# A change to a kernel

A Trainium2 kernel in raw Bass. Each change is traced through the code before it is run; then its result is given, and at the end why.

## The inputs

From the reference program:

~~~python
D_MODEL = 1024
BATCH = 1
SEQ = 256
DEPTH = 2
DEC_BATCH = 8
DEC_SEQ = 1
PAST_LEN = 2048
PAGE_SIZE = 128
N_EVEN = (DEPTH + 1) // 2
N_ODD = DEPTH // 2
SSD_HEAD_DIM = 64
SSD_HEADS = 16
D_SSD = SSD_HEADS * SSD_HEAD_DIM
SSD_GROUPS = 4
SSD_HEADS_PER_GROUP = SSD_HEADS // SSD_GROUPS
SSD_STATE = 128
SSD_CONV = 4
SSD_CHUNK = 128
SSD_CONV_DIM = D_SSD + 2 * SSD_GROUPS * SSD_STATE
DT_MIN = 0.001
DT_MAX = 0.1
GMLP_CHUNK = 128
GMLP_GROUPS = 8
D_GMLP = D_MODEL
GMLP_GROUP_DIM = D_GMLP // GMLP_GROUPS
IN_DIM = D_SSD + SSD_CONV_DIM + SSD_HEADS + 2 * D_GMLP
MIX_DIM = D_SSD + D_GMLP
D_CONF = D_MODEL
CONF_KERNEL = 31
D_FF = 2816
N_EXPERTS = 8
TOP_K = 2
RMS_EPS = 1e-6
LN_EPS = 1e-5
kernel_name = "hybrid_ssd_gmlp_conformer_moe_step"
~~~

The reference program's inputs, by name, type and shape:

~~~text
x_prompt: float32 [1, 256, 1024]
x_sample: float32 [8, 1, 1024]
state_ssm: float32 [1, 8, 16, 64, 128]
state_ssd_conv: float32 [1, 8, 3, 2048]
state_conf_conv: float32 [1, 8, 30, 1024]
norm_mix_even: float32 [1, 1024]
w_in_even: float32 [1, 1024, 5136]
ssd_conv_w: float32 [1, 4, 2048]
ssd_conv_b: float32 [1, 2048]
ssd_dt_bias: float32 [1, 16]
ssd_a_log: float32 [1, 16]
ssd_d: float32 [1, 16]
ssd_norm: float32 [1, 1024]
gmlp_ln_g: float32 [1, 1024]
gmlp_ln_b: float32 [1, 1024]
gmlp_w_s: float32 [1, 8, 128, 128]
gmlp_b_s: float32 [1, 8, 128]
w_out_even: float32 [1, 2048, 1024]
norm_ffn_even: float32 [1, 1024]
ffn_w_gate: float32 [1, 1024, 2816]
ffn_w_up: float32 [1, 1024, 2816]
ffn_w_down: float32 [1, 2816, 1024]
norm_mix_odd: float32 [1, 1024]
conf_w1: float32 [1, 1024, 2048]
conf_b1: float32 [1, 2048]
conf_dw_w: float32 [1, 31, 1024]
conf_dw_b: float32 [1, 1024]
conf_ln_g: float32 [1, 1024]
conf_ln_b: float32 [1, 1024]
conf_w2: float32 [1, 1024, 1024]
conf_b2: float32 [1, 1024]
norm_ffn_odd: float32 [1, 1024]
moe_router: float32 [1, 1024, 8]
moe_w_gate: float32 [1, 8, 1024, 2816]
moe_w_up: float32 [1, 8, 1024, 2816]
moe_w_down: float32 [1, 8, 2816, 1024]
final_norm: float32 [1024]
~~~

## The kernel

This version passes the check below. Parts that the changes do not touch are left out, as marked.

~~~python
from contextlib import ExitStack
import concourse.bass as bass
from concourse import mybir
F32 = mybir.dt.float32
I32 = mybir.dt.int32
ALU = mybir.AluOpType
ACT = mybir.ActivationFunctionType
AX = mybir.AxisListType
P = 128
D = 1024
DC = D // P
TP = 256
TS = 8
T = TP + TS
BLK = 3
ROWS = (P, P, TS)
XBC = 16
HEADS = 16
HD = 64
GR = 4
NST = 128
FF = 2816
FC = FF // P
EXP = 8
FIRST_EXPERT = 0
SEQ_RANK = (0, 4, 1, 5, 2, 3, 6, 7)
SEQ_CAP = (96, 64, 128, 64, 96, 96, 64, 64)
REPS = {64: 1, 96: 2, 128: 2}
STATIC = 7
XROUNDS = 4
SCAT = DC // 2
PIECES = 18
RING_PIECES = 10
RING_UNITS = 34
QALL = 11 * P
HTK = (0, 2, 4, 1, 3, 5)
DBLK = ((0, 3), (3, 7), (7, 11))
THIRDS = len(DBLK)
WIDE = [P * (b1 - b0) for b0, b1 in DBLK]
UP_ORDER = (0, 4, 10)
DOWN_ORDER = (8, 14, 16)
PLACES = (0, 1, 2, 3, 4, 5, 6, 8, 7, 9) + tuple(range(RING_PIECES, PIECES))
def piece_table():
    units = [0] * PIECES
    for k, (b0, b1) in enumerate(DBLK):
        for n in list(range(UP_ORDER[k], UP_ORDER[k] + 4)) + [DOWN_ORDER[k], DOWN_ORDER[k] + 1]:
            units[n] = b1 - b0
    at, starts = 0, [0] * PIECES
    for n in PLACES:
        at = 0 if n == RING_PIECES else at
        starts[n] = at
        at += units[n]
        assert at <= RING_UNITS
    before = [range(RING_PIECES, PIECES) if n < RING_PIECES else range(RING_PIECES) for n in range(PIECES)]
    last = [max(m for m in before[n] if starts[m] < starts[n] + units[n] and starts[n] < starts[m] + units[m])
            for n in range(PIECES)]
    slots = list(range(RING_PIECES))
    for n in range(RING_PIECES, PIECES):
        slots.append(min(m for m in range(RING_PIECES) if last[m] >= n and m not in slots[RING_PIECES:]))
        assert slots[n] <= last[n]
    return units, starts, last, slots
UNITS, STARTS, LAST_OVER, PIECE_SLOT = piece_table()
PIECE_OF = {}
for _k in range(THIRDS):
    for _j in range(4):
        PIECE_OF[UP_ORDER[_k] + _j] = (("gate", "up")[_j % 2], _k, _j // 2)
    for _r in range(2):
        PIECE_OF[DOWN_ORDER[_k] + _r] = ("down", _k, _r)
EARLY = (0, 8, 1, 5, 6, 2, 3, 4, 7, 9)
EARLY_WAIT = {0: ("cg", 7), 1: ("taps", 4), 5: ("taps", 6), 6: ("taps", 7), 2: ("w2", 3), 4: ("w2", 7), 7: ("ht", 5)}
SLOT_SEMS = ("w_slot0", "mw1", "w_slot1", "w_small0", "w_slot2", "w_slot3", "mw6", "w_small1", "mw8", "w_small2")
GATE_DONE = (3, 7, 13)
UP_DONE = (4, 8, 14)
KC = 31
PE_CHUNKS = (4, 5, 6, 7)
DVE_CHUNKS = (0, 1, 2, 3)
TAPS_BETWEEN = 15
MEANS_AFTER = ((), (0, 4), (1, 5), (6, 7, 2, 3))
TG = 8
CB = 32
REPL = TP + 4 * (TG - 1)
ITEMS = 1 + EXP * XROUNDS
LOADS = FF // 256
RMS_EPS = 1e-6
LN_EPS = 1e-5
NEG_BIG = -1e30
PARAMS = (("norm_mix_even", 8), ("ssd_conv_b", 16), ("ssd_norm", 8), ("gmlp_ln_g", 8), ("gmlp_ln_b", 8),
          ("norm_ffn_even", 8), ("norm_mix_odd", 8), ("conf_b1", 16), ("conf_dw_b", 8), ("conf_ln_g", 8),
          ("conf_ln_b", 8), ("conf_b2", 8), ("norm_ffn_odd", 8))
COL = {}
for _name, _n in PARAMS:
    COL[_name] = sum(n for _, n in PARAMS[:len(COL)])
PROWS = sum(n for _, n in PARAMS)
COL["ssd_conv_w"] = 128
COL["conf_dw_w"] = 256
def psum_tiles():
    out = []
    def add(name, *drained):
        out.append((name, drained))
    for i in range(6):
        add(("xT", i), ("xT_ready", i + 1))
    add("par", ("par_ready", 2))
    add("cols", ("cols_ready", 1))
    for i in range(2):
        add(("wsT", i), ("wsT_ready", i + 1))
    add("cbufT", ("cbuf_ready", 1))
    for c in range(XBC):
        add(("xbc", c), ("raw_ready", c + 1))
    add("dtp", ("dtp_ready", 1))
    for i in range(4):
        add(("crow", i), ("crow_ready", i + 1))
    add("dt", ("dt_raw", 2))
    for c in range(DC):
        add(("v", c), ("gv_ready", c + 1))
        if c == 1:
            for i in range(2):
                add(("sBC", i), ("sbc_ready", i + 1))
            add("dtT", ("dtT_ready", 1))
            add("dtrep", ("dtrep_ready", 1))
    for c in range(DC):
        add(("u", c), ("u_ready", c + 1))
    add("cs", ("cs_ready", 1))
    for i in range(4):
        add(("xtok", i), ("xdt_ready", i + 1))
    for q in range(2):
        add(("Btok", q), ("btok_ready", q + 1))
    for i in range(2):
        add(("vrow", i), ("vrow_ready", i + 1))
    for i in range(4):
        add(("vtok", i), ("vtok_ready", i + 1))
    for g in range(DC):
        add(("mx", g), ("gout_ready", 2 * g + 2))
    for i in range(2):
        add(("prevT", i), ("prevT_ready", i + 1))
    for i in range(9):
        if i < 8:
            add(("z", i), ("z_raw", i + 1))
            add(("cb", i), ("m_ready", i + 1))
            add(("cr", i), *((("seg_ready", 4 * i + 4),) + ((("ecs_ready", i - 3),) if i >= 4 else ())))
        if i >= 1:
            add(("y", i - 1), ("y_ready", 2 * i))
    for i in range(2):
        add(("fst", i), ("fst_ready", i + 1))
    for g in range(GR):
        add(("gn", g), ("gn_read", g + 1))
    for c in range(DC):
        add(("wo", c), ("res_ready", c + 1))
    for f in range(FC):
        add(("fg", f), ("fg_scaled", f + 1))
        add(("fu", f), ("fu_scaled", f + 1))
    add("wp", ("conv_prep", 1))
    for i in range(4):
        add(("cbT", i), ("ccb_ready", i + 1))
    for c in range(DC):
        add(("fd", c), ("res_ready", 8 + c + 1))
    for c in range(DC):
        add(("cv", c), ("ca_ready", c + 1))
        add(("cg", c), ("sg_ready", c + 1))
    for n, c in enumerate(PE_CHUNKS):
        add(("taps", c), ("cc_taps", n + 1))
    for i in range(2):
        add(("crw", i), ("crw_ready", i + 1))
    for c in range(DC):
        add(("w2", c), ("res_ready", 16 + c + 1))
    for i in range(3):
        add(("ht", i), ("htok_ready", i + 1))
        if i == 0:
            add("lg", ("lg_ready", 2))
    add("rtok", ("rtok_ready", 2))
    for i in range(3, 6):
        add(("ht", i), ("htok_ready", i + 1))
    add("pos", ("pos_ready", 2))
    return out
def bank_uses():
    at = [1, 1]
    out = []
    for s in range(EXP + 1):
        cap = SEQ_CAP[min(s, EXP - 1)]
        def use(*banks):
            got = tuple(at[b - 4] if b in banks else None for b in (4, 5))
            for b in banks:
                at[b - 4] += 1
            return got
        item = {"start": tuple(at)}
        item["selT"] = use(4, 5) if s and SEQ_CAP[s - 1] == 96 else use(4)
        item["T0"] = use(4) if cap == 64 else use(4, 5)
        if s:
            item["scat"] = use(4, 5)
            for _ in range(SCAT - 1):
                use(4, 5)
        item["T1"] = use(5) if cap == 64 else use(4, 5)
        item["T2"] = use(4) if cap == 64 else use(4, 5)
        item["gather"] = use(4, 5)
        out.append(item)
    return out
USES = bank_uses()
STEP4 = USES[EXP]["start"][0] - USES[EXP - 1]["start"][0]
STEP5 = USES[EXP]["start"][1] - USES[EXP - 1]["start"][1]
XMULS = THIRDS * REPS[SEQ_CAP[EXP - 1]]
MULS = [sum(THIRDS * REPS[SEQ_CAP[k]] for k in range(s)) for s in range(EXP + 1)]
MIDS = [sum(THIRDS * (SEQ_CAP[k] == 96) for k in range(s)) for s in range(EXP + 1)]
def build(nc, i, o):
    TILES = psum_tiles()
    NUM = {name: n for n, (name, _) in enumerate(TILES)}
    RING = 7
    ctx = ExitStack()
    with ctx:
        def sb(name, cols, dt=F32, parts=P):
            return ctx.enter_context(nc.sbuf_tensor(name, [parts, cols], dt))
        sems = {}
        def sem(name):
            if name not in sems:
                sems[name] = ctx.enter_context(nc.semaphore(name))
            return sems[name]
        for _, drained in TILES:
            for s, _ in drained:
                sem(s)
        both = sb("both", 32256 + 20800)
        big = both[:, 0:32256]
        ring = big[:, 0:24576]
        sBC = big[0:TS, 25600:26624]
        bstile = big[:, 26624:27648]
        XTt = big[:, 27648:29760]
        Ht = big[:, 29760:31872]
        upper = big[:, 31872:32000]
        supper = big[:, 32000:32128]
        negm = big[:, 32128:32256]
        XT = XTt[:, :].rearrange("p (c t) -> p c t", c=DC)
        H = Ht[:, :].rearrange("p (c t) -> p c t", c=DC)
# ... lines 230 to 239 left out
        def reg(at, n):
            return region[:, at:at + n]
# ... lines 242 to 248 left out
        GV = reg(8496, DC * T).rearrange("p (c t) -> p c t", c=DC)
# ... lines 250 to 267 left out
        Z = mix[:, 0:DC, :]
        U = mix[:, DC:XBC, :]
# ... lines 270 to 275 left out
        def scr(at, n):
            return ring[:, 12288 + at:12288 + at + n]
# ... lines 278 to 294 left out
        bcd = nc.dram_tensor("sample_rows", [TS, 1024], F32).ap()
        BCS = [BCr[:, :, 0:512], BCr[:, :, 512:1024], scr(0, 1024).rearrange("p (s n) -> p s n", s=2),
               big[:, 24576:25600].rearrange("p (s n) -> p s n", s=2)]
        BC_OF = (0, 1, 3, 2, 0, 1, 0, 3)
        BC_FREE = {4: 1, 5: 2, 6: 5, 7: 3}
        BC_ALL = [16 * BC_OF.count(n) for n in range(4)]
        BC_COUNT = [16 * (BC_OF[:k].count(BC_OF[k]) + 1) for k in range(TS)]
        HT = reg(0, FC * T).rearrange("p (f t) -> p f t", f=FC)
        NPE = len(PE_CHUNKS)
# ... lines 304 to 314 left out
        CC = reg(CA0 + 8240, DC * T).rearrange("p (c t) -> p c t", c=DC)
# ... lines 316 to 321 left out
        spread = [nc.dram_tensor(f"spread{n}", [P, REPL + 3], F32).ap() for n in range(NPE)]
# ... lines 323 to 338 left out
        L = rt[:, 0:24]
# ... lines 340 to 355 left out
        NT = EXP + EXP * XROUNDS + 2
# ... lines 357 to 373 left out
        LAST_BANK = ((1, 3), (0, 2), (7, 5))
# ... lines 375 to 381 left out
        hrows = nc.dram_tensor("hrows", [T, D], F32).ap()
        psum = [ctx.enter_context(nc.psum_tensor(f"ps{b}", [P, 512], F32)) for b in range(8)]
        STAT = psum[7]
        def tile(name):
            return psum[NUM[name] % RING]
        def filled(eng, name):
            eng.wait_ge(sem("psum_full"), NUM[name] + 1)
# ... lines 389 to 393 left out
        NSM = len(small_steps)
        NBIG = len(big_steps)
        LAST_TILE = [("xbc", 4 * k + 3) for k in range(4)] + [(x, 4 * k + 3) for x in "vuz" for k in range(2)]
# ... lines 397 to 400 left out
        DMAS = {"in": 1, "out": 1, "ffn": 2, "down": 1, "conf1": 2, "conf2": 1}
        STEP = {}
# ... lines 403 to 408 left out
        REP_SEMS = [(f"w_small{n}", arrived[f"w_small{n}"]) for n in range(3)] + [(f"copied{n}", BC_ALL[n]) for n in (2, 3)]
        for n in range(3):
            arrived[f"w_small{n}"] += 64
        PIECE_SEMS = [(name, arrived.get(name, 0)) for name in SLOT_SEMS]
        def piece_cols(at):
            return both[:, 1024 * STARTS[at]:1024 * (STARTS[at] + UNITS[at])]
# ... lines 415 to 418 left out
        def wview(step):
            n, slot, _, _ = STEP[step]
            return ring[:, 4096 * slot:4096 * (slot + 1)] if n < NSM else ring[:, 6144 * slot:6144 * (slot + 1)]
# ... lines 422 to 507 left out
            def weights_of(e):
                return {"gate": i["moe_w_gate"][0, e].rearrange("a (c p) n -> p (a c) n", p=P),
                        "up": i["moe_w_up"][0, e].rearrange("a (c p) n -> p (a c) n", p=P),
                        "down": i["moe_w_down"][0, e]}
            def load_piece(of, at):
                what, k, part = PIECE_OF[at]
                b0, b1 = DBLK[k]
                if what == "down":
                    dst = piece_cols(at).rearrange("p (b n) -> p b n", b=b1 - b0)
                    first = 256 * b0 + part * WIDE[k]
                    src = of[what][:, first:first + WIDE[k], :].rearrange("a (p b) n -> p (a b) n", p=P)
                else:
                    dst = piece_cols(at).rearrange("p (c n) -> p c n", c=4)
                    src = of[what][:, 4 * part:4 * part + 4, 256 * b0:256 * b0 + 2 * WIDE[k]]
                sp.dma_start(dst, src).then_inc(sem(PIECE_SEMS[PIECE_SLOT[at]][0]), 32)
# ... lines 523 to 533 left out
                    sp.wait_ge(sem("w_used"), LAST_OVER[at] + 1)
                    load_piece(of, at)
            def expert(e, seq):
                of = weights_of(bass.ds(e, 1))
                for at in range(PIECES):
                    if at >= RING_PIECES:
                        sp.wait_ge(sem("w_used"), seq * PIECES + (LAST_OVER[at] + 1))
                    else:
                        sp.wait_ge(sem("w_used"), seq * PIECES + (LAST_OVER[at] + 1 - PIECES))
                    load_piece(of, at)
            first_expert()
            sp.wait_ge(sem("ord_ready"), 1)
            def chosen(s):
                return sp.value_load(tint[0:1, s], min_val=0, max_val=EXP - 1)
# ... lines 548 to 563 left out
        def _(pool):
            g = nc.gpsimd
            order = [0]
            def then(ins):
                order[0] += 1
                ins.then_inc(sem("pool_step"), 1)
                pool.wait_ge(sem("pool_step"), order[0])
# ... lines 571 to 598 left out
            def load_state(b):
                pool.dma_start(st[:, b % 4], sdram[:, b]).then_inc(sem(f"st_loaded{b % 4}"), 16)
# ... lines 601 to 605 left out
            def decay(b):
                pool.wait_ge(sem(f"st_loaded{b % 4}"), 16 * (b // 4 + 1))
                s = st[:, b % 4]
                g.tensor_tensor(s, s, bc(drv[:, :, 8 + b], 2, [P, DC, NST]), ALU.mult).then_inc(sem("st_decayed"), 1)
# ... lines 610 to 632 left out
            for s in range(EXP):
                g.memset(seqr[:, s:s + 1], float(SEQ_RANK[s])).then_inc(sem("route_const"), 1)
                g.memset(capv[:, s:s + 1], float(SEQ_CAP[s])).then_inc(sem("route_const"), 1)
            g.iota(iota32, pattern=[[0, 4], [1, P // 4]], base=64, channel_multiplier=0,
                   allow_small_or_imprecise_dtypes=True).then_inc(sem("route_const"), 1)
# ... lines 638 to 652 left out
            def fetch_rows(s, t):
                cap = SEQ_CAP[min(s + 1, EXP - 1)]
                pool.wait_ge(sem("rows_known"), t + (s + 1))
                if s:
                    pool.wait_ge(sem("t_full5"), t * STEP5 + (USES[s - 1]["gather"][1] + 1))
                pool.sem_inc(sem("fetch_turn"), 1)
                pool.indirect_dma_start(
                    out=xrow[0:cap, :], out_offset=None, in_=hrows[:, :],
                    in_offset=bass.IndirectOffsetOnAxis(ap=rowidx[0:cap, 0:1], axis=0)).then_inc(sem("rows_loaded"), 16)
            pool.wait_ge(sem("crw_stored"), 32)
            pool.wait_ge(sem("hrows_stored"), 48)
            for s in range(STATIC):
                fetch_rows(s, 0)
            pool.wait_ge(sem("rounds_ready"), 1)
            items = pool.value_load(tint[0:1, 0:1], min_val=1, max_val=ITEMS)
            with pool.Fori(0, items) as t:
                fetch_rows(STATIC, t)
            for b in range(4):
                pool.wait_ge(sem(f"st_stored{b}"), 32)
# ... lines 672 to 676 left out
        def _(act):
# ... lines 678 to 682 left out
            def square(k, c, SQ):
                if k == 0:
                    act.wait_ge(sem("xT_ready"), 6)
                else:
                    act.wait_ge(sem("res_ready"), 8 * (k - 1) + c + 1)
                a.activation(SQ[:, c, :], (accT if k == 3 else XT)[:, c, :], ACT.Square).then_inc(sem("sq_ready"), 1)
            def load_root_table():
                a.activation(eps[:, 2:3], eps[:, 0:1], ACT.Sqrt)
            def root(name, e):
                act.wait_ge(sem("stat_full"), STATS.index(name) + 1)
                a.activation(rstd[:, :], STAT[:, 0:T], ACT.Sqrt, scale=1.0 / D, bias=eps[:, e:e + 1]).then_inc(
                    sem("stat_read"), 1)
# ... lines 695 to 736 left out
            def sample_bc(k):
                if k == 0:
                    act.wait_ge(sem("x_loaded"), 64)
                if k >= 4:
                    act.wait_ge(sem("sy_mul"), BC_FREE[k])
                act.dma_start(BCS[BC_OF[k]], bcd[k:k + 1, :].rearrange("a (s n) -> a s n", s=2).broadcast_to(
                    [P, 2, 512])).then_inc(sem(f"copied{BC_OF[k]}"), 16)
# ... lines 744 to 839 left out
            def replicate(n):
                c = PE_CHUNKS[n]
                act.wait_ge(sem("ca_ready"), c + 1)
                if n >= 2:
                    act.wait_ge(sem(REP_SEMS[n - 2][0]), REP_SEMS[n - 2][1] + 64)
                act.dma_start(spread[n], ca[:, c, 0:REPL + 3]).then_inc(sem(f"copied{n % 2}"), 16)
# ... lines 846 to 897 left out
            def moe_xg(cap, n4):
                act.wait_ge(sem("t_full4"), n4 + 1)
                a.activation(xg[:, 0:4, 0:cap], psum[4][:, 0:4 * cap].rearrange("p (c j) -> p c j", c=4),
                             ACT.Copy).then_inc(sem("t_free4"), 1)
            def moe_item(s, t):
                cap = SEQ_CAP[s]
                reps = REPS[cap]
                used = PIECES * s + t * PIECES
                def silu(k):
                    if cap == 96:
                        act.wait_ge(sem("mid_gate"), MIDS[s] + k + 1)
                    else:
                        act.wait_ge(sem("w_used"), used + GATE_DONE[k])
                    for r in range(reps):
                        n = MULS[s] + reps * k + r
                        if s == STATIC and not k:
                            act.wait_ge(sem("moe_mul"), t * XMULS + n)
                        elif n >= 2:
                            act.wait_ge(sem("moe_mul"), t * XMULS + (n - 1))
                        if cap == 96 and r:
                            act.wait_ge(sem("w_used"), used + UP_DONE[k])
                            ins = a.activation(sgm[n % 2][64:128, 0:WIDE[k]], psum[2 + k % 2][0:64, 0:WIDE[k]],
                                               ACT.Silu)
                        else:
                            ins = a.activation(sgm[n % 2][:, 0:WIDE[k]], psum[r if reps == 2 else k % 2][:, 0:WIDE[k]],
                                               ACT.Silu)
                        ins.then_inc(sem("moe_silu"), 1)
                def columns(k):
                    b0, b1 = DBLK[k]
                    n4, n5 = USES[s][f"T{k}"]
                    nb = b1 - b0
                    if n4 is not None:
                        act.wait_ge(sem("t_full4"), t * STEP4 + (n4 + 1))
                        src = psum[4][:, 0:P * nb]
                        if cap == P:
                            a.activation(hT128[:, b0:b1, 0, :], src.rearrange("p (b j) -> p b j", b=nb), ACT.Copy).then_inc(
                                sem("t_free4"), 1)
                        else:
                            a.activation(hTt[:, P * b0:P * b1], src, ACT.Copy).then_inc(sem("t_free4"), 1)
                    if n5 is not None:
                        act.wait_ge(sem("t_full5"), t * STEP5 + (n5 + 1))
                        src = psum[5][:, 0:P * nb]
                        if cap == 96:
                            a.activation(hTt[:, 1408 + 64 * b0:1408 + 64 * b1], psum[5][:, 0:64 * nb], ACT.Copy).then_inc(
                                sem("t_free5"), 1)
                        elif cap == P:
                            a.activation(hT128[:, b0:b1, 1, :], src.rearrange("p (b j) -> p b j", b=nb), ACT.Copy).then_inc(
                                sem("t_free5"), 1)
                        else:
                            a.activation(hTt[:, P * b0:P * b1], src, ACT.Copy).then_inc(sem("t_free5"), 1)
                for k in range(THIRDS):
                    silu(k)
                    columns(k)
                moe_xg(SEQ_CAP[min(s + 1, EXP - 1)], t * STEP4 + USES[s]["gather"][0])
                act.wait_ge(sem("w_used"), used + PIECES)
                n = 64 if cap == 64 else P
                a.activation(ysb[0:n, 0:512], psum[6][0:n, :], ACT.Copy).then_inc(sem("ysb_lo"), 1)
            moe_xg(SEQ_CAP[0], 0)
            act.wait_ge(sem("gate_diff"), 1)
            a.activation(gt12[:, 0:3], v12[:, 0:3], ACT.Exp).then_inc(sem("gate_exp"), 1)
            for s in range(STATIC):
                moe_item(s, 0)
            act.wait_ge(sem("rounds_ready"), 1)
            items = act.value_load(tint[0:1, 0:1], min_val=1, max_val=ITEMS)
            with act.Fori(0, items) as t:
                moe_item(STATIC, t)
            load_root_table()
            for k in range(BLK):
# ... lines 966 to 975 left out
        def _(dve):
            v = nc.vector
            order = [0]
            def then(ins):
                order[0] += 1
                ins.then_inc(sem("dve_step"), 1)
                dve.wait_ge(sem("dve_step"), order[0])
            def after(ins):
                order[0] += 1
                ins.then_inc(sem("dve_step"), 1)
            def reach():
                dve.wait_ge(sem("dve_step"), order[0])
            def col(name, c):
                return par[:, COL[name] + c:COL[name] + c + 1]
            def norm(k, gain):
                dve.wait_ge(sem("stat_read"), STATS.index(f"norm{k}") + 1)
                then(v.reciprocal(rstd[:, :], rstd[:, :]))
                for c in range(DC):
                    v.scalar_tensor_tensor(out=H[:, c, :], in0=XT[:, c, :], scalar=col(gain, c), in1=rstd[:, :],
                                           op0=ALU.mult, op1=ALU.mult).then_inc(sem("h_ready"), 1)
# ... lines 996 to 1059 left out
            def layer_norm_mean(name, src, dst_sem):
                dve.wait_ge(sem("stat_full"), STATS.index(name) + 1)
                v.tensor_scalar(muS[:, :], STAT[:, 0:T], 1.0 / D, None, ALU.mult).then_inc(sem("stat_read"), 1)
                dve.wait_ge(sem("stat_read"), STATS.index(name) + 1)
                for c in range(DC):
                    v.tensor_tensor(src[:, c, :], src[:, c, :], muS[:, :], ALU.subtract).then_inc(sem(dst_sem), 1)
            def layer_norm_rstd(name):
                dve.wait_ge(sem("stat_read"), STATS.index(name) + 1)
                then(v.reciprocal(rstd[:, :], rstd[:, :]))
# ... lines 1069 to 1080 left out
            def sample_in(k):
                dve.wait_ge(sem(f"copied{BC_OF[k]}"), BC_COUNT[k])
                v.tensor_tensor(
                    t2.rearrange("p (g r n) -> p g r n", g=GR, r=2),
                    bc(BCS[BC_OF[k]][:, 0].rearrange("p (g n) -> p g n", g=GR), 2, [P, GR, 2, NST]),
                    bc(sxd[:, :, k].rearrange("p (g r) -> p g r", r=2), 3, [P, GR, 2, NST]),
                    ALU.mult).then_inc(sem("t2_ready"), 1)
                dve.wait_ge(sem("t2_ready"), k + 1)
                dve.wait_ge(sem("st_decayed"), k + 1)
                now = st[:, k % 4]
                v.tensor_tensor(now, now, t2.rearrange("p (c n) -> p c n", c=DC), ALU.add).then_inc(sem("st_new"), 1)
            def sample_out(k):
                dve.wait_ge(sem("st_new"), k + 1)
                v.tensor_tensor(
                    t3.rearrange("p (g r n) -> p g r n", g=GR, r=2),
                    bc(BCS[BC_OF[k]][:, 1].rearrange("p (g n) -> p g n", g=GR), 2, [P, GR, 2, NST]),
                    st[:, k % 4].rearrange("p (g r) n -> p g r n", r=2), ALU.mult).then_inc(sem("sy_mul"), 1)
                dve.wait_ge(sem("sy_mul"), k + 1)
                then(v.tensor_reduce(sy[:, :, k], t3.rearrange("p (c n) -> p c n", c=DC), AX.X, ALU.add))
# ... lines 1100 to 1225 left out
            def inverse_root(k):
                dve.wait_ge(sem("stat_read"), STATS.index(f"norm{k}") + 1)
                then(v.reciprocal(rstd[:, :], rstd[:, :]))
            residual(0, "wo", gain="norm_ffn_even")
            inverse_root(1)
            def gated_up(f):
                filled(dve, ("fu", f))
                v.tensor_tensor(HT[:, f, :], tile(("fu", f))[:, 0:T], rstd[:, :], ALU.mult).then_inc(
                    sem("fu_scaled"), 1)
                dve.wait_ge(sem("fu_scaled"), f + 1)
                dve.wait_ge(sem("fg_ready"), f + 1)
                v.tensor_tensor(HT[:, f, :], HT[:, f, :], siluG[:, f % 2, :], ALU.mult).then_inc(sem("fh_ready"), 1)
# ... lines 1238 to 1274 left out
            def taps(limit):
                while limit and (chains or waiting):
                    while waiting and len(chains) < 2:
                        chains.append((waiting.pop(0), 0, 0))
                    chain = tap(chains.pop(0))
                    if chain[1] < KC:
                        chains.append(chain)
                    limit -= 1
# ... lines 1283 to 1357 left out
            def select(cap, at):
                for b in range(BLK):
                    ins = v.tensor_scalar(Sel[:, b, 0:cap], iota[:, 0:cap], at(b), None, ALU.is_equal)
                ins.then_inc(sem("sel_ready"), 1)
            select(SEQ_CAP[0], lambda b: pos0[:, b:b + 1])
            dve.wait_ge(sem("pos_ready"), 2)
            then(v.scalar_tensor_tensor(out=key, in0=cnt, scalar=8.0, in1=eidx, op0=ALU.mult, op1=ALU.subtract))
# ... lines 1365 to 1378 left out
            def moe_xg(cap, n5):
                dve.wait_ge(sem("t_full5"), n5 + 1)
                v.tensor_copy(xg[:, 4:8, 0:cap], psum[5][:, 0:4 * cap].rearrange("p (c j) -> p c j", c=4)).then_inc(
                    sem("t_free5"), 1)
            moe_xg(SEQ_CAP[0], 0)
            then(v.tensor_tensor(tmp24, L, m1, ALU.mult))
            then(v.tensor_reduce(v12[:, 3:6], k8(tmp24), AX.X, ALU.add))
# ... lines 1386 to 1395 left out
            for r in range(XROUNDS):
                after(v.tensor_scalar(nrf[:, 1 + r:2 + r], nrf[:, 0:1], float(SEQ_CAP[EXP - 1] * r), None,
                                      ALU.is_gt))
            reach()
# ... lines 1400 to 1414 left out
            for r in range(XROUNDS):
                after(v.scalar_tensor_tensor(out=ptab[:, :, EXP * (r + 1):EXP * (r + 2)], in0=k8(pm),
                                             scalar=-1000.0 - float(SEQ_CAP[EXP - 1] * r), in1=bc(capv, 1, [P, BLK, EXP]), op0=ALU.add,
                                             op1=ALU.subtract))
            reach()
            def rows_known(s, t):
                cap = SEQ_CAP[min(s + 1, EXP - 1)]
                if s:
                    dve.wait_ge(sem("rows_loaded"), t * 16 + 16 * s)
                v.tensor_copy(rowidx[0:cap, :], psum[4][0:cap, BLK * P:BLK * P + 1]).then_inc(sem("rows_known"), 1)
            def gates_turned(n4, n5=None, rows=None):
                dve.wait_ge(sem("t_full4"), n4 + 1)
                if rows:
                    rows_known(*rows)
                v.tensor_copy(SelGT[:, :], psum[4][:, 0:BLK * P]).then_inc(sem("t_free4"), 1)
                if n5 is not None:
                    dve.wait_ge(sem("t_full5"), n5 + 1)
                    v.tensor_copy(SelXT[:, :], psum[5][:, 0:BLK * P]).then_inc(sem("t_free5"), 1)
            def scattered(n4, n5):
                for b in range(SCAT):
                    lo, hi = accT[:, b, :], accT[:, SCAT + b, :]
                    dve.wait_ge(sem("t_full4"), n4 + (b + 1))
                    v.tensor_tensor(lo, lo, psum[4][:, 0:T], ALU.add).then_inc(sem("t_free4"), 1)
                    dve.wait_ge(sem("t_full5"), n5 + (b + 1))
                    v.tensor_tensor(hi, hi, psum[5][:, 0:T], ALU.add).then_inc(sem("t_free5"), 1)
            def moe_item(s, t):
                cap = SEQ_CAP[s]
                reps = REPS[cap]
                used = PIECES * s + t * PIECES
                def multiply(k):
                    b0, b1 = DBLK[k]
                    def in_blocks(of, p0=0, p1=P):
                        return of[p0:p1, 0:WIDE[k]].rearrange("p (q b) -> p b q", b=b1 - b0)
                    def act_of(r, p0=0):
                        return act_sb[p0:P, r, P * b0:P * b1].rearrange("p (b q) -> p b q", q=P)
                    if cap == 96:
                        dve.wait_ge(sem("mid_up"), MIDS[s] + k + 1)
                        n = MULS[s] + 2 * k
                        dve.wait_ge(sem("moe_silu"), n + 1)
                        v.tensor_tensor(act_of(0), in_blocks(sgm[n % 2]), in_blocks(psum[1]), ALU.mult).then_inc(
                            sem("moe_mul"), 1)
                        dve.wait_ge(sem("w_used"), used + UP_DONE[k])
                        dve.wait_ge(sem("moe_silu"), n + 2)
                        v.tensor_tensor(act_of(1, 64), in_blocks(sgm[(n + 1) % 2], 64), in_blocks(psum[2 + k % 2], 64),
                                        ALU.mult).then_inc(sem("moe_mul"), 1)
                        return
                    dve.wait_ge(sem("w_used"), used + UP_DONE[k])
                    for r in range(reps):
                        n = MULS[s] + reps * k + r
                        dve.wait_ge(sem("moe_silu"), t * XMULS + (n + 1))
                        v.tensor_tensor(act_of(r), in_blocks(sgm[n % 2]),
                                        in_blocks(psum[2 + (r if reps == 2 else k % 2)]), ALU.mult).then_inc(
                            sem("moe_mul"), 1)
                multiply(0)
                if s:
                    gates_turned(t * STEP4 + USES[s]["selT"][0], USES[s]["selT"][1], (s, t))
                else:
                    dve.wait_ge(sem("t_full4"), USES[s]["selT"][0] + 1)
                    rows_known(s, t)
                    dve.wait_ge(sem("rows_known"), 1)
                    dve.sem_inc(sem("t_free4"), 1)
                for b in range(BLK):
                    own = slice(s, s + 1) if s < STATIC else bass.ds(t + STATIC, 1)
                    ins = v.tensor_scalar(SelG[:, b, :], (iota if cap == P else iota64)[:, :], ptab[:, b, own],
                                          gtab[:, b, own], ALU.is_equal, ALU.mult)
                    if cap == 96:
                        ins = v.tensor_scalar(SelX[:, b, :], iota32, ptab[:, b, own], gtab[:, b, own],
                                              ALU.is_equal, ALU.mult)
                ins.then_inc(sem("selg_ready"), 1)
                select(SEQ_CAP[min(s + 2, EXP - 1)],
                       slot_of(slice(s + 2, s + 3) if s < STATIC else bass.ds(t + EXP + 1, 1)))
                multiply(1)
                if s:
                    scattered(t * STEP4 + USES[s]["scat"][0], t * STEP5 + USES[s]["scat"][1])
                multiply(2)
                moe_xg(SEQ_CAP[min(s + 1, EXP - 1)], t * STEP5 + USES[s]["gather"][1])
                dve.wait_ge(sem("w_used"), used + PIECES)
                if cap != 64:
                    ins = v.tensor_copy(ysb[:, 512:1024], psum[7][:, :])
                else:
                    ins = v.tensor_copy(ysb[64:128, 0:512], psum[6][64:128, :])
                ins.then_inc(sem("ysb_hi"), 1)
            def slot_of(at):
                return lambda b: ptab[:, b, at]
            dve.wait_ge(sem("crw_stored"), 32)
            dve.wait_ge(sem("t_full4"), 1)
            select(SEQ_CAP[1], slot_of(slice(1, 2)))
            for s in range(STATIC):
                moe_item(s, 0)
            items = dve.value_load(tint[0:1, 0:1], min_val=1, max_val=ITEMS)
            with dve.Fori(0, items) as t:
                moe_item(STATIC, t)
            gates_turned(items * STEP4 + (USES[EXP]["start"][0] - STEP4))
            dve.wait_ge(sem("fgain_loaded"), 16)
# ... lines 1509 to 1522 left out
        def _(pe):
            mm, tr = nc.tensor.matmul, nc.tensor.transpose
            turn = [0]
            def claim(name):
                n = turn[0]
                assert TILES[n][0] == name, (TILES[n][0], name)
                turn[0] += 1
                if n >= RING:
                    for s, value in TILES[n - RING][1]:
                        pe.wait_ge(sem(s), value)
                return psum[n % RING]
            def done(ins):
                ins.then_inc(sem("psum_full"), 1)
            def weights(step):
                _, _, name, value = STEP[step]
                pe.wait_ge(sem(name), value)
                return wview(step)
            def project(name, w, cols, nk, src, fresh=None):
                ps = claim(name)
                for c in range(nk):
                    if fresh:
                        pe.wait_ge(sem(fresh[0]), fresh[1] + c + 1)
                    ins = mm(ps[:, 0:T], w[:, c, cols:cols + P], src[:, c, :], start=c == 0, stop=c == nk - 1)
                done(ins)
            def stat(name, ready, first, SQ, c, n=DC):
                k = STATS.index(name)
                if c == 0 and k:
                    pe.wait_ge(sem("stat_read"), k)
                pe.wait_ge(sem(ready), first + c + 1)
                ins = mm(STAT[:, 0:T], ones[:, :], SQ[:, c, :], start=c == 0, stop=c == n - 1)
                if c == n - 1:
                    ins.then_inc(sem("stat_full"), 1)
            def stat_part(name, ready, SQ):
                pe.wait_ge(sem("stat_read"), STATS.index(name))
                for c in range(DC):
                    g = 32 * (c % 4)
                    pe.wait_ge(sem(ready), c + 1)
                    ins = mm(STAT[g:g + 32, 0:T], ones[:, 0:32], SQ[:, c, :], start=c < 4, stop=c >= 4)
                ins.then_inc(sem("stat_full"), 1)
            def stat_joined(name, part):
                pe.wait_ge(sem("stat_read"), STATS.index(name))
                mm(STAT[:, 0:T], ones[:, :], part, start=True, stop=True).then_inc(sem("stat_full"), 1)
            def keep_busy(n, src):
                for _ in range(n):
                    mm(STAT[:, 0:T], ident[:, :], src, start=True, stop=True)
            def stat_two(k):
                pe.wait_ge(sem("stat_read"), STATS.index(f"norm{k}"))
                pe.wait_ge(sem("sq_summed"), k)
                mm(STAT[:, 0:T], ones[:, :], SQ2[:, 0, :], start=True, stop=False)
                pe.wait_ge(sem("sq_ready"), 8 * k + DC)
                mm(STAT[:, 0:T], ones[:, :], SQ2[:, DC - 1, :], start=False, stop=True).then_inc(sem("stat_full"), 1)
# ... lines 1574 to 1750 left out
            AHEAD = 3
# ... lines 1752 to 1819 left out
            MEAN_ORDER = sum(MEANS_AFTER, ())
# ... lines 1821 to 1873 left out
            def turn_rows(name, m, k, src):
                ps = claim((name, m))
                n = ROWS[k // 2]
                for j in range(4):
                    c = 4 * (k % 2) + j
                    ins = tr(ps[0:n, P * j:P * (j + 1)], src[:, c, P * (k // 2):P * (k // 2) + n], ident[:, :])
                done(ins)
# ... lines 1881 to 1907 left out
            def gather(cap, value, n4, n5, halves=(0, 1)):
                pe.wait_ge(sem("sel_ready"), value)
                for half in halves:
                    n = (n4, n5)[half]
                    if not isinstance(n, int) or n:
                        pe.wait_ge(sem(f"t_free{4 + half}"), n)
                    for c in range(4):
                        d = 4 * half + c
                        for b in range(BLK):
                            ins = mm(psum[4 + half][:, cap * c:cap * (c + 1)], htok[:, b, P * d:P * (d + 1)],
                                     Sel[:, b, 0:cap], start=b == 0, stop=b == BLK - 1)
                    ins.then_inc(sem(f"t_full{4 + half}"), 1)
            def turn_rows_in(cap, value, n4, n5, looped):
                pe.wait_ge(sem("rows_loaded"), value)
                for half, n in enumerate((n4, n5)):
                    pe.wait_ge(sem(f"t_free{4 + half}"), n)
                    for c in range(4):
                        d = 4 * half + c
                        out, rows = psum[4 + half][:, cap * c:cap * (c + 1)], xrow[0:cap, P * d:P * (d + 1)]
                        if looped:
                            ins = mm(out, rows, ident[0:cap, 0:cap], start=True, stop=True)
                        else:
                            ins = tr(out, rows, ident[0:cap, 0:cap])
                    ins.then_inc(sem(f"t_full{4 + half}"), 1)
# ... lines 1932 to 1940 left out
                    for b in range(BLK):
                        ins = mm(psum[4][0:cap, BLK * P:BLK * P + 1], Sel[:, b, 0:cap], tokid[:, b:b + 1],
                                 start=b == 0, stop=b == BLK - 1)
                ins.then_inc(sem("t_full4"), 1)
                if n5 is not None:
                    pe.wait_ge(sem("t_free5"), n5)
                    for b in range(BLK):
                        ins = tr(psum[5][:, P * b:P * (b + 1)], SelX[:, b, :], ident[:, :])
                    ins.then_inc(sem("t_full5"), 1)
            def scatter(cap, value, selT, n4, n5, blocks):
                if 0 in blocks:
                    pe.wait_ge(sem("ysb_lo"), value)
                    pe.wait_ge(sem("ysb_hi"), value)
                    pe.wait_ge(sem("t_free4"), selT + 1)
                for b in blocks:
                    at = slice(P * b, P * b + P)
                    if cap == 96:
                        pe.wait_ge(sem("t_free4"), n4 + b)
                        pe.wait_ge(sem("t_free5"), n5 + b)
                        for m, turned in enumerate((SelGT, SelXT)):
                            for h in range(2):
                                rows = slice(64 * h, 64 * h + 64)
                                ins = mm(psum[4 + h][:, 0:T], ysb[rows, 512 * m + P * b:512 * m + P * b + P],
                                         turned[rows, 0:T], start=m == 0, stop=m == 1)
                                if m:
                                    ins.then_inc(sem(f"t_full{4 + h}"), 1)
                        continue
                    for h, n in enumerate((n4, n5)):
                        pe.wait_ge(sem(f"t_free{4 + h}"), n + b)
                        if cap == P:
                            ins = mm(psum[4 + h][:, 0:T], ysb[:, 512 * h + P * b:512 * h + P * b + P], SelGT[:, 0:T],
                                     start=True, stop=True)
                        else:
                            ins = mm(psum[4 + h][:, 0:T], ysb[64 * h:64 * h + 64, at], SelGT[64 * h:64 * h + 64, 0:T],
                                     start=True, stop=True)
                        ins.then_inc(sem(f"t_full{4 + h}"), 1)
            def sum_rows(k, h):
                n = ROWS[k]
                for j in range(4):
                    mm(psum[LAST_BANK[k][h]][0:n, P * j:P * (j + 1)], accT[:, 4 * h + j, P * k:P * k + n], ident[:, :],
                       start=j == 0, stop=False)
            def mark_sums(opened):
                for b, n in ((0, P), (1, P), (2, P), (3, P), (7, TS)):
                    mm(psum[b][0:n, 0:1], ones[0:1, 0:n], ones[0:1, 0:1], start=opened, stop=not opened)
            def moe_item(s, t):
                cap = SEQ_CAP[s]
                reps = REPS[cap]
                first = MULS[s]
                def piece(n):
                    slot = PIECE_SLOT[n]
                    loads = PIECE_SLOT.count(slot)
                    name, base = PIECE_SEMS[slot]
                    pe.wait_ge(sem(name), t * (32 * loads) + (base + 32 * (loads * s + n // RING_PIECES + 1)))
                    return piece_cols(n)
                def up(k, n, turned=None, between=None):
                    count = first + reps * k if reps == 2 else first + max(k - 1, 0)
                    for j in range(2):
                        if j and turned is not None:
                            turn_act(turned)
                        for m in range(2):
                            if count and not j:
                                pe.wait_ge(sem(("moe_silu", "moe_mul")[m]), t * XMULS + count)
                            w = piece(n + 2 * j + m).rearrange("p (c r q) -> p c r q", c=4, r=2)
                            for c in range(4):
                                for r in range(2):
                                    if cap == P:
                                        out = psum[2 * m + r][:, 0:WIDE[k]]
                                    else:
                                        out = psum[2 * m + k % 2][64 * r:64 * r + 64, 0:WIDE[k]]
                                    ins = mm(out, xg[:, 4 * j + c, 0:cap], w[:, c, r, :], start=j + c == 0,
                                             stop=j + c == 4)
                            ins.then_inc(sem("w_used"), 1)
                            if between:
                                between(2 * j + m)
                def up_mid(k, n, turned=None, between=None):
                    for j in range(2):
                        if j and turned is not None:
                            turn_act(turned)
                        ws = []
                        for m in range(2):
                            if not j and first + k:
                                pe.wait_ge(sem(("moe_silu", "moe_mul")[m]), first + max(2 * k - 1, 0))
                            w = piece(n + 2 * j + m).rearrange("p (c r q) -> p c r q", c=4, r=2)
                            ws.append(w)
                            for c in range(4):
                                for r in range(2):
                                    ins = mm(psum[m][64 * r:64 * r + 64, 0:WIDE[k]], xg[:, 4 * j + c, 0:64], w[:, c, r, :],
                                             start=j + c == 0, stop=j + c == 4)
                            if j:
                                ins.then_inc(sem(("mid_gate", "mid_up")[m]), 1)
                            if between and j + m == 0:
                                between(0)
                        if not j and first + k:
                            pe.wait_ge(sem("moe_mul"), first + max(2 * k - 2, 0))
                        for c in range(4):
                            for m in range(2):
                                for r in range(2):
                                    at = 64 * m + 32 * r
                                    ins = mm(psum[2 + k % 2][at:at + 32, 0:WIDE[k]], xg[:, 4 * j + c, 64:96],
                                             ws[m][:, c, r, :], start=j + c == 0, stop=j + c == 4)
                        ins.then_inc(sem("w_used"), 2)
                def turn_act(k):
                    b0, b1 = DBLK[k]
                    pe.wait_ge(sem("moe_mul"), t * XMULS + (first + reps * (k + 1)))
                    for bank, at, step in ((4, USES[s][f"T{k}"][0], STEP4), (5, USES[s][f"T{k}"][1], STEP5)):
                        if at is None:
                            continue
                        pe.wait_ge(sem(f"t_free{bank}"), t * step + at)
                        for b in range(b0, b1):
                            if cap == 96 and bank == 5:
                                ins = tr(psum[5][:, 64 * (b - b0):64 * (b - b0 + 1)],
                                         act_sb[64:128, 1, P * b:P * (b + 1)], ident[64:128, 64:128])
                                continue
                            ins = tr(psum[bank][:, P * (b - b0):P * (b - b0 + 1)],
                                     act_sb[:, bank - 4 if cap == P else 0, P * b:P * (b + 1)], ident[:, :])
                        ins.then_inc(sem(f"t_full{bank}"), 1)
                def down(k, n, between=None):
                    b0, b1 = DBLK[k]
                    for bank, at, step in ((4, USES[s][f"T{k}"][0], STEP4), (5, USES[s][f"T{k}"][1], STEP5)):
                        if at is not None:
                            pe.wait_ge(sem(f"t_free{bank}"), t * step + (at + 1))
                    if k == 0 and s:
                        pe.wait_ge(sem("ysb_lo"), t + s)
                        pe.wait_ge(sem("ysb_hi"), t + s)
                    ws = []
                    for r in range(2):
                        w = piece(n + r).rearrange("p (b n) -> p b n", b=b1 - b0)
                        ws.append(w)
                        for b in range(b0, b1):
                            for h in range(2):
                                if cap == P:
                                    out, lhsT = psum[6 + h][:, :], hT128[:, b, r, :]
                                else:
                                    out, lhsT = psum[6][64 * h:64 * h + 64, :], hT64[:, b, r, :]
                                ins = mm(out, lhsT, w[:, b - b0, 512 * h:512 * (h + 1)], start=b + r == 0,
                                         stop=b + r == 11)
                        if cap != 96:
                            ins.then_inc(sem("w_used"), 1)
                        if between:
                            between(r + 1)
                    if cap == 96:
                        for b in range(b0, b1):
                            for h in range(2):
                                for r in range(2):
                                    at = 64 * h + 32 * r
                                    ins = mm(psum[7][at:at + 32, :], hT32[:, b, r, :],
                                             ws[r][:, b - b0, 512 * h:512 * (h + 1)], start=b == 0, stop=b == 10)
                        ins.then_inc(sem("w_used"), 2)
                if cap == 96:
                    up = up_mid
                pe.wait_ge(sem("t_free4"), t * STEP4 + ((USES[s - 1]["gather"][0] if s else 0) + 1))
                pe.wait_ge(sem("t_free5"), t * STEP5 + ((USES[s - 1]["gather"][1] if s else 0) + 1))
                if s == STATIC:
                    mark_sums(False)
                up(0, 0)
                turn_gates(t + s, t * STEP4 + USES[s]["selT"][0], USES[s]["selT"][1],
                           (SEQ_CAP[min(s + 1, EXP - 1)], s, t + (s + 2)))
                up(1, 4, 0)
                def scatter_block(b):
                    scatter(SEQ_CAP[s - 1], t + s, t * STEP4 + USES[s]["selT"][0], t * STEP4 + USES[s]["scat"][0],
                            t * STEP5 + USES[s]["scat"][1], (b,))
                if s:
                    scatter_block(0)
                down(0, 8, scatter_block if s else None)
                def between_up(i):
                    if i == 0 and s:
                        scatter_block(3)
                    if s == STATIC and i == 1:
                        pe.wait_ge(sem("moe_mul"), t * XMULS + (first + 2 * reps))
                        pe.wait_ge(sem("t_free4"), t * STEP4 + (USES[s]["scat"][0] + SCAT))
                        pe.wait_ge(sem("t_free5"), t * STEP5 + (USES[s]["scat"][1] + SCAT))
                    if s == STATIC and i:
                        sum_rows(*((0, 0), (0, 1), (2, 0))[i - 1])
                def between_down(r):
                    if r == 1:
                        turn_act(2)
                    if s == STATIC:
                        sum_rows(1, r - 1)
                up(2, 10, 1, between_up)
                down(1, 14, between_down)
                turn_rows_in(SEQ_CAP[min(s + 1, EXP - 1)], t * 16 + 16 * (s + 1), t * STEP4 + USES[s]["gather"][0],
                             t * STEP5 + USES[s]["gather"][1], s >= STATIC)
                down(2, 16)
            def drained(banks):
                for n in range(len(TILES) - RING, len(TILES)):
                    if n % RING in banks:
                        for s, value in TILES[n][1]:
                            pe.wait_ge(sem(s), value)
            pe.wait_ge(sem("htok_ready"), 6)
            drained((5,))
            gather(SEQ_CAP[0], 1, 0, 0, (1,))
            drained((4,))
            gather(SEQ_CAP[0], 1, 0, 0, (0,))
            drained((0, 1, 2, 3, 6))
            for s in range(STATIC):
                moe_item(s, 0)
            pe.wait_ge(sem("rounds_ready"), 1)
            items = pe.value_load(tint[0:1, 0:1], min_val=1, max_val=ITEMS)
            pe.wait_ge(sem("moe_silu"), MULS[STATIC])
            pe.wait_ge(sem("moe_mul"), MULS[STATIC])
            mark_sums(True)
            with pe.Fori(0, items) as t:
                moe_item(STATIC, t)
            after = items * STEP4 + (USES[EXP]["start"][0] - STEP4)
            turn_gates(items + STATIC, after)
            pe.wait_ge(sem("t_free5"), items * STEP5 + (USES[EXP]["start"][1] - STEP5))
            sum_rows(2, 1)
            pe.wait_ge(sem("ysb_lo"), items + STATIC)
            pe.wait_ge(sem("ysb_hi"), items + STATIC)
            pe.wait_ge(sem("t_free4"), after + 1)
            for k in range(BLK):
                n = ROWS[k]
                for h in range(2):
                    mm(psum[LAST_BANK[k][h]][0:n, :], SelGT[64 * h:64 * h + 64, P * k:P * k + n],
                       ysb[64 * h:64 * h + 64, 0:512], start=False, stop=True).then_inc(sem("psum_full"), 1)
STATS = ("norm0", "lnv_mean_part", "lnv_mean", "lnv_var_part", "lnv_var", "norm1", "norm2", "lnc_mean", "lnc_var", "norm3")
_INS = ['x_prompt', 'x_sample', 'state_ssm', 'state_ssd_conv', 'state_conf_conv', 'norm_mix_even', 'w_in_even',
        'ssd_conv_w', 'ssd_conv_b', 'ssd_dt_bias', 'ssd_a_log', 'ssd_d', 'ssd_norm', 'gmlp_ln_g', 'gmlp_ln_b',
        'gmlp_w_s', 'gmlp_b_s', 'w_out_even', 'norm_ffn_even', 'ffn_w_gate', 'ffn_w_up', 'ffn_w_down',
        'norm_mix_odd', 'conf_w1', 'conf_b1', 'conf_dw_w', 'conf_dw_b', 'conf_ln_g', 'conf_ln_b', 'conf_w2',
        'conf_b2', 'norm_ffn_odd', 'moe_router', 'moe_w_gate', 'moe_w_up', 'moe_w_down', 'final_norm']
_OUTS = [("y_prompt", (1, TP, D)), ("y_sample", (TS, 1, D)), ("ssm_prompt", (1, 1, HEADS, HD, NST)),
         ("ssd_conv_prompt", (1, 1, 3, XBC * P)), ("conf_conv_prompt", (1, 1, KC - 1, D)),
         ("ssm_sample", (1, TS, HEADS, HD, NST)), ("ssd_conv_sample", (1, TS, 3, XBC * P)),
         ("conf_conv_sample", (1, TS, KC - 1, D)), ("gmlp_v", (1, TS, 1, D))]
def kernel(**inputs):
    import numpy as _np
    import concourse.bacc as _bacc
    from concourse import mybir as _mybir
    from concourse.bass_utils import run_bass_kernel_spmd as _run
    nc = _bacc.Bacc("TRN2", target_bir_lowering=False, num_devices=1, dynamic_dma_scratch_size=8192)
    arrays, ins, outs = {}, {}, {}
    for name in _INS:
        a = _np.ascontiguousarray(inputs[name])
        arrays[f"in_{name}_dram"] = a
        ins[name] = nc.dram_tensor(f"in_{name}_dram", a.shape, _mybir.dt.from_np(a.dtype), kind="ExternalInput").ap()
    for name, shape in _OUTS:
        outs[name] = nc.dram_tensor(f"out_{name}_dram", shape, _mybir.dt.float32, kind="ExternalOutput").ap()
    build(nc, ins, outs)
    r = _run(nc, [arrays], core_ids=[0])
    return tuple(r.results[0][f"out_{name}_dram"] for name, _ in _OUTS)
~~~

## The check

Each version is built for the chip and then run in the instruction-level simulator with its race detector on. The run must end, and the outputs must be finite and agree with the reference within bounds. A version can fail by a data race, a semaphore race, a deadlock, NaN or inf, wrong values, a read of memory that it has not written, or a refusal by the build. The simulator fills memory that was never written with NaN and refuses most reads of bytes that still belong to an earlier tile.

## Change 1, to the kernel above

~~~diff
--- before.py
+++ after.py
@@ -23,8 +23,8 @@
 FC = FF // P
 EXP = 8
 FIRST_EXPERT = 0
-SEQ_RANK = (0, 4, 1, 5, 2, 3, 6, 7)
-SEQ_CAP = (96, 64, 128, 64, 96, 96, 64, 64)
+SEQ_RANK = (0, 4, 2, 5, 1, 6, 3, 7)
+SEQ_CAP = (64, 64, 96, 64, 128, 64, 96, 64)
 REPS = {64: 1, 96: 2, 128: 2}
 STATIC = 7
 XROUNDS = 4
@@ -2138,6 +2138,7 @@
             items = pe.value_load(tint[0:1, 0:1], min_val=1, max_val=ITEMS)
             pe.wait_ge(sem("moe_silu"), MULS[STATIC])
             pe.wait_ge(sem("moe_mul"), MULS[STATIC])
+            pe.wait_ge(sem("ysb_hi"), STATIC)
             mark_sums(True)
             with pe.Fori(0, items) as t:
                 moe_item(STATIC, t)
~~~

### Trace

1. Hunks.
   - `SEQ_RANK`, `SEQ_CAP`: order of experts and rows per position. They feed `bank_uses()`, `MULS`, `MIDS`, `STEP4/5`, `select`, `fetch_rows`, `scatter`, and banks 0-7.
   - PE, before `mark_sums(True)`: adds `pe.wait_ge(sem("ysb_hi"), STATIC)`; concerns bank 7.

2. Are capacities still enough? Positions are 64, 64, 96, 64, 128, 64, 96, 64. Ranks 1, 2, 3 keep 128, 96, 96; ranks 4-7 keep 64; rank 0 falls from 96 to 64. Rows beyond a capacity go to later rounds: `scalar=-1000.0 - float(SEQ_CAP[EXP - 1] * r)` less `capv`, four rounds of 64 per expert. 64 + 256 = 320 exceeds T = 264, so no token is dropped. `SEQ_RANK` is still a permutation beginning with 0. Some of the ordering lines are left out.

3. First item, s=0, cap 64. `at=[1,1]`: selT takes bank-4 use 1, T0 bank-4 use 2, T1 bank-5 use 1, T2 bank-4 use 3, gather 4 and 2. `turn_act`, `columns` and `down` take the same `USES`, and skip None. `up` has count 0 for k=0 and 1 (banks 0/2, then 1/3, after `drained((0, 1, 2, 3, 6))`); k=2 waits for 1 on `moe_silu` and `moe_mul` before reusing 0/2. Closed.

4. Does 64 to 96 (1→2, 5→6) keep banks ordered? MULS = 0,3,6,12,15,21,24,30. At s=2 `up_mid` waits `moe_silu>=6`, then `moe_mul>=6`, then `moe_mul>=6` again before bank 2: the old item is drained. MIDS at s=2 is 0 and at s=6 is 3, matching the six mid increments.

5. 96 to 64 (2→3): `count=12`; m=0 waits `moe_silu>=12`, m=1 `moe_mul>=12`. Bank 1, read by the multiply, is rewritten at k=1, after that wait on the same queue. 64 to 128 (3→4) waits for 15 on both, 128 to 64 (4→5) for 21. Banks 6 and 7 are guarded by `ysb_lo`/`ysb_hi >= t + s` at `down(0)`.

6. Position 6 is now 96, so `down` writes bank 7, and `tensor_copy(ysb[:, 512:1024], psum[7][:, :])` reads it. `mark_sums(True)` opens bank 7 with `start`, and the Trainium skill's PSUM page has collisions by bank and quadrant. Could the opening overtake the copy? `ysb_hi` gains 1 per item; item 6 makes it 7, the value awaited. The copy increments on completion. Its chain needs only PE work already issued, so no cycle arises. Banks 0-3 are covered by `MULS[7]=30` on both semaphores.

7. The loop, s=7, first trip t=0. `selT` now takes both banks because `SEQ_CAP[6] == 96`. DVE's `gates_turned(..., USES[s]["selT"][1], (s, t))` reads `SelXT`; `scatter(SEQ_CAP[s - 1], ...)` runs the 96 branch on item 6's `ysb`, with `SelXT` turned from item 6's `SelX`. All correct for t=0. Bank-5 copying precedes `scattered`, so the first scatter's `t_free5` wait also covers `SelXT`. `turn_gates` is only partly printed; its bank-5 half is visible.

8. A second trip, t=1: do the same calls hold? Bank 4 gets `t * STEP4`, but the bank-5 argument is `USES[s]["selT"][1]` with no `t * STEP5`, in both `moe_item`s. DVE's `t_full5` wait is already met, so after bank 4 it may copy bank 5 while PE transposes `SelX` into it: a bank conflict. The scatter also uses the 96 branch after a cap-64 item, adding stale `ysb[:, 512:1024]` through stale `SelX`. Previously `SEQ_CAP[6]` was 64 and this argument was None.

9. Does t=1 occur? Only if `items > 1`, that is, if some expert overflows. `items` is loaded from `tint`, computed from the routed counts; its minimum is 1. Ranks 1-7 have the capacities they had, so the only new overflow is rank 0 with over 64 rows. Total assignments are 528 against 640 places. The counts are input data, so the printed lines cannot settle this.

10. Exit with items=1: `after = USES[EXP]["start"][0]`, as STEP4 cancels; bank 5 likewise. The last item is cap 64, so final `turn_gates` has no bank-5 part and the tail reads `ysb[..., 0:512]`. Bank 7 is untouched by item 7's `down`, so its sums survive.

11. Operands: shapes 64, 96 and 128 were all used before; no new buffer. In cap 64 `ysb` columns 512+ are not read except by step 8's branch, and item 2 writes `SelX` before its first reading in item 3.

12. Weighing: for one trip every count closes, and the riskiest new access, `mark_sums` on bank 7, is closed by the added `ysb_hi` wait. The bank-5 race is real but needs an overflow round. The capacities look fitted to counts that do not overflow, so a narrow pass is forecast; otherwise a race comes first.

Verdict before the run: it passes the check (chance of passing: 58 in 100).

### Result

The version passed the check. It also gave the right result on a Trainium2 chip.

## Why change 1 passed

A near version failed with a data race:

~~~text
PsumBankConflict: PSUM bank conflict (core 0): DVE READ(ps7) and the earlier PE WRITE(ps7) both use PSUM bank 7, partitions 0-31, and nothing orders them: the earlier instruction is PE instruction #3305 and engine DVE is only synchronized with PE instructions through #3295.
Prior Instruction I-7479 :  PE Matmult out=[dt.float32@ps7_set:[[512, 8], [1, 1]]] in=[dt.float32@ones_set:[[128, 1], [1, 1]], dt.float32@ones_set:[[128, 1], [1, 8]]] start_tensor_calc=False stop_tensor_calc=True tile_size=(32, 32) tile_position=(0, 0) 
[cut]
~~~

From that version to this one:

~~~diff
--- before.py
+++ after.py
@@ -2139,4 +2139,5 @@
             pe.wait_ge(sem("moe_silu"), MULS[STATIC])
             pe.wait_ge(sem("moe_mul"), MULS[STATIC])
+            pe.wait_ge(sem("ysb_hi"), STATIC)
             mark_sums(True)
             with pe.Fori(0, items) as t:
~~~

The riskiest access is `mark_sums` on bank 7. Position 6 now has 96 rows, so `down` fills bank 7 and DVE drains it with `v.tensor_copy(ysb[:, 512:1024], psum[7][:, :])`. The waits on `MULS[STATIC]`, 30 on both semaphores, cover banks 0-3 only. The item's own `pe.wait_ge(sem("ysb_hi"), t + s)` comes later, in `down(0)`. The added `pe.wait_ge(sem("ysb_hi"), STATIC)` asks for 7, which the copy of position 6 supplies.

The near version lacks that line alone. Its message pairs a DVE read of `ps7` with PE #3305: eight output rows, `start_tensor_calc=False stop_tensor_calc=True`, which is the bank-7 matmul of `mark_sums(False)`. DVE is ordered through #3295; the ten instructions after it are likely the five of `mark_sums(True)` and the five of `mark_sums(False)`. The new wait precedes both.

Before change 1 position 6 had 64 rows, and its copy read `psum[6][64:128, :]`. The last bank-7 copy was position 5's, awaited by `ysb_hi` in position 6's `down(0)`. The rule, that two engines may not use one bank and quadrant at once, is from the Trainium skill's PSUM page; the message shows it enforced.

The trace in hindsight. The forecast was right. Step 6 decided it; step 10 showed that bank 7 keeps its sums afterwards. One detail of step 7 is false: `gates_turned` does not read `SelXT`, it writes it, by `v.tensor_copy(SelXT[:, :], psum[5][:, 0:BLK * P])`; the reader is PE's `scatter`. The step's conclusion for t=0 does not depend on it. The message names the matmul of `mark_sums(False)` where step 6 named `mark_sums(True)`; one wait covers both.

Step 8's fault is in the passing version by its printed lines: `USES[s]["selT"][1]` carries no `t * STEP5`, and the scatter keeps the 96 branch on a second trip. It needs `items` above 1; that case is not run as far as the result tells, and the pass makes a single trip likely, no more. Step 9 left the counts open, and step 12's "look fitted" is a guess. Step 7 rested on the partly printed `turn_gates`, step 2 on ordering lines left out.

To carry over. When reordering item sizes moves a bank's last drain to just before code that reopens that bank, check that the reopening engine waits for that drain and not only for the drains of other banks. Check also that a static count made non-None inside a runtime loop carries its per-trip term.
